# A change to a kernel

A Trainium2 kernel in Tile. Each change is traced through the code before it is run; then its result is given, and at the end why.

## The inputs

From the reference program:

~~~python
D_MODEL = 1024
BATCH = 1
SEQ = 512
DEPTH = 2
F_WIDTH = D_MODEL
F_GROUP_DIM = 128
F_GROUPS = F_WIDTH // F_GROUP_DIM
RET_HEADS = 4
RET_DK = D_MODEL // RET_HEADS
RET_DV = D_MODEL // RET_HEADS
RET_QK = RET_HEADS * RET_DK
RET_V = RET_HEADS * RET_DV
CHUNK = 128
ROPE_BASE = 10000.0
DECAY_OFFSET_FWD = 0.0
DECAY_OFFSET_BWD = 0.5
D_FF = 2816
CONV_WIDTH = 3
N_MOD = 6
EPS = 1e-6
IN_SIZES = (F_WIDTH, RET_QK, RET_QK, RET_V, RET_V, D_MODEL, D_MODEL)
D_IN = F_WIDTH + 2 * RET_QK + 2 * RET_V + 2 * D_MODEL
DEPTH_2 = 1
CTX_LEN = 256
GRID_W = 64
N_MOD_2 = 9
M_HEADS = 4
M_HD = 128
M_W = M_HEADS * M_HD
CONV_W = 3
POOL_WINDOWS = (2, 4, 8, 16)
POOL_GROUPS = len(POOL_WINDOWS)
POOL_W = 512
POOL_GW = POOL_W // POOL_GROUPS
MIX_W = M_W + POOL_W
M_COLS = 3 * M_W + 4 * M_HEADS
IN_COLS = M_COLS + POOL_W
_drawn_inputs = setup_inputs
def setup_inputs(seed=0):
    out = dict(first_inputs(seed))
    for name, value in second_inputs(seed + 1).items():
        if name != "x":
            out[name + "_2"] = value
    return out
def setup_inputs(seed=0):
    import zlib
    import numpy as np
    out = dict(_drawn_inputs(seed))
    spreads = {}
    factors = {'norm1_g': 6.387,
     'norm2_g': 5.009,
     'conv_b': 5.343,
     'conv_b_2': 3.691,
     'i_bias_2': 8.0,
     'head_norm_2': 4.978}
    for name, (base, spread) in spreads.items():
        noise = np.random.default_rng([zlib.crc32(name.encode()), seed]).standard_normal(out[name].shape)
        drawn = base * np.exp(spread * noise) if base else spread * noise
        out[name] = __import__('jax').numpy.asarray(drawn.astype(out[name].dtype))
    for name, factor in factors.items():
        out[name] = (out[name] * factor).astype(out[name].dtype)
    return out
~~~

## The kernel

This version passes the check below. Parts that the changes do not touch are left out, as marked.

~~~python
import math
from contextlib import ExitStack
import numpy as np
import concourse.bass as bass
import concourse.tile as tile
from concourse import mybir
from concourse._compat import with_exitstack
from concourse.masks import make_identity
F32 = mybir.dt.float32
F32R = mybir.dt.float32r
BF16 = mybir.dt.bfloat16
I32 = mybir.dt.int32
AF = mybir.ActivationFunctionType
ALU = mybir.AluOpType
PSUM = bass.MemoryType.PSUM
P = 128
D = 1024
KD = D // P
S = 512
DEPTH = 2
DFF = 2816
NPAIR = DFF // P
HEADS = 4
CTX = 256
T2 = CTX + S
EPS = 1e-6
GROUPS1 = [(0, 5), (5, 10), (10, 16), (16, 22)]
GROUPS2 = [(0, 4), (4, 8), (8, 12), (12, 16), (16, 22)]
GROUPS3 = [(0, 6), (6, 12), (12, 18), (18, 22)]
HALVES = [(0, 256), (256, 512)]
RGUESS = 1596981248.0
RA, RB, RC, RD = -3.957985960161154, 4.58417016965793, -0.8428823065236795, 1.486394837158597
LEAD = 0.3741598747514828
WMAX = 1056
COLS = [
# ... lines 36 to 40 left out
COFF = {}
# ... lines 42 to 45 left out
NCOLS = _o
@with_exitstack
def tile_two_blocks(ctx: ExitStack, tc: tile.TileContext, I, out):
    nc = tc.nc
    pe, act, dve, pool_e, sp = nc.tensor, nc.scalar, nc.vector, nc.gpsimd, nc.sync
    cst = ctx.enter_context(tc.tile_pool(name="cst", bufs=1))
    xp = ctx.enter_context(tc.tile_pool(name="xp", bufs=1))
    wp = ctx.enter_context(tc.tile_pool(name="wp", bufs=4))
    hp = ctx.enter_context(tc.tile_pool(name="hp", bufs=8))
    tp = ctx.enter_context(tc.tile_pool(name="tp", bufs=6))
    crs = ExitStack()
    crp = crs.enter_context(tc.tile_pool(name="crp", bufs=1, side="right"))
    pp = ctx.enter_context(tc.tile_pool(name="pp", bufs=6, space=PSUM))
    sp_ = ctx.enter_context(tc.tile_pool(name="spp", bufs=2, space=PSUM))
    uid = [0]
    def nm(s):
        uid[0] += 1
        return f"{s}_{uid[0]}"
    def T(n=S, tag="t", pool=None, dt=F32, p=P, bufs=None):
        t = (pool or tp).tile([p, n], dt, tag=tag, name=nm(tag), bufs=bufs)
        return t
    def PS(n=S, tag="mm"):
        pool = pp if tag == "mm" else sp_
        return pool.tile([P, 512], F32, tag=tag, name=nm(tag))[:, :n]
    def f(ap):
        return ap.bitcast(F32)
    ident = cst.tile([P, P], F32, name="ident")
    make_identity(nc, ident)
    identL = cst.tile([P, P], F32, name="identL")
    dve.tensor_scalar(identL, ident, LEAD, None, op0=ALU.mult)
    meanc = cst.tile([P, 3], F32, name="meanc")
# ... lines 77 to 79 left out
    zero = cst.tile([1, P], BF16, name="zero")
    dve.memset(zero, 0.0)
    def col(name, i):
        o = COFF[name] + i
        return cols[:, o:o + 1]
    bgq = []
    bgr = [0.0, 0.0]
    def wload(src, n, p=P, eng=None):
        raw = wp.tile([P, WMAX], F32, tag="raw", name=nm("raw"), bufs=4)
        sp.dma_start(raw[:p, :n], src)
        w = wsplit(raw[:p, :n], n, p, eng)
        bgr[0] += bgr[1]
        while bgr[0] >= 1.0:
            bgr[0] -= 1.0
            if bgq:
                bgq.pop(0)()
        return w
    def wsplit(raw, n, p=P, eng=None):
        hi = wp.tile([P, WMAX], F32R, tag="whi", name=nm("whi"))
        lo = wp.tile([P, WMAX], F32R, tag="wlo", name=nm("wlo"))
        act.activation(hi[:p, :n], raw, AF.Copy)
        (eng or dve).tensor_tensor(lo[:p, :n], raw, f(hi[:p, :n]), op=ALU.subtract)
        return hi[:p, :n], lo[:p, :n]
    def whold(src, n, slots):
        raw = wp.tile([P, WMAX], F32, tag="raw", name=nm("raw"), bufs=4)
        sp.dma_start(raw[:, :n], src)
        hi, lo = slots()
        act.activation(hi, raw[:, :n], AF.Copy)
        dve.tensor_tensor(lo, raw[:, :n], f(hi), op=ALU.subtract)
        return hi, lo
    def wk(w, k, width=P):
        return w[0][:, k * width:(k + 1) * width], w[1][:, k * width:(k + 1) * width]
    def split(src, hi, lo, eng=None):
        act.activation(hi, src, AF.Copy)
        (eng or dve).tensor_tensor(lo, src, f(hi), op=ALU.subtract)
    def mm(outs, ws, first=True, last=True):
        n = len(ws)
        for k, (wh, wl) in enumerate(ws):
            for ps, r in outs:
                pe.matmul(ps, lhsT=wh, rhs=r[k][0], start=first and k == 0, stop=False)
                pe.matmul(ps, lhsT=wh, rhs=r[k][1], start=False, stop=False)
            for ps, r in outs:
                pe.matmul(ps, lhsT=wl, rhs=r[k][0], start=False, stop=last and k == n - 1)
    def rsqrt_small(m, n, tag="sy"):
# ... lines 124 to 139 left out
        return y
    def mean_sq(parts, n):
        nt = n // P
        pm = PS(nt, "sm")
        pe.matmul(pm, lhsT=zero, rhs=zero[:, 0:nt], start=True, stop=False)
        for i, (sq, mc) in enumerate(parts):
            for t in range(nt):
                pe.matmul(pm[:, t:t + 1], lhsT=sq[:, t * P:(t + 1) * P], rhs=meanc[:, mc:mc + 1],
                          start=False, stop=i == len(parts) - 1 and t == nt - 1)
        return pm
    def bcast(y, n):
        pr = PS(n, "sm")
        for t in range(n // P):
            pe.matmul(pr[:, t * P:(t + 1) * P], lhsT=y[:, t:t + 1].to_broadcast([P, P]), rhs=identL,
                      start=True, stop=True)
        return pr
    def rstd_bcast(parts, n):
        return bcast(rsqrt_small(mean_sq(parts, n), n // P), n)
    def sumsq(tiles, n, scale=None, tail=2, na=1):
        both = T() if scale else T(S, "acc", bufs=1)
        parts = [both[:, i * n:(i + 1) * n] for i in range(na)]
# ... lines 161 to 177 left out
    def cut(tiles, c):
        return [t[:, c[0]:c[1]] for t in tiles]
    def hslots(n, tags=("hh", "hl"), pool=None):
        return [((pool or hp).tile([P, n], F32R, tag=tags[0], name=nm(tags[0]), bufs=8),
                 (pool or hp).tile([P, n], F32R, tag=tags[1], name=nm(tags[1]), bufs=8)) for _ in range(KD)]
    def scale_shift(tiles, R, G, SH, h, c):
        n = c[1] - c[0]
        for k, t in enumerate(tiles):
            hi, lo = h[k][0][:, c[0]:c[1]], h[k][1][:, c[0]:c[1]]
            tt = T()[:, :n]
            dve.scalar_tensor_tensor(tt, t, G(k), R, op0=ALU.mult, op1=ALU.mult)
            act.activation(hi, tt, AF.Identity, bias=SH(k))
            dve.scalar_tensor_tensor(lo, tt, SH(k), f(hi), op0=ALU.add, op1=ALU.subtract)
    def norm_part(tiles, c, G, SH, h, tail=1):
        xs = cut(tiles, c)
        R = rstd_bcast(sumsq(xs, c[1] - c[0], tail=tail), c[1] - c[0])
        scale_shift(xs, R, G, SH, h, c)
    def silu_row(src, pool):
        b = pool.tile([P, D], F32, tag="crow", name=nm("crow"))
        sg = wp.tile([P, WMAX], F32, tag="raw", name=nm("csig"), bufs=4)[:, :D]
        sp.dma_start(b, src.to_broadcast([P, D]))
        act.activation(sg, b, AF.Sigmoid)
        dve.tensor_tensor(b, b, sg, op=ALU.mult)
        return b
    def modcols(src, dsts, idx, raws=None):
        for n_, i in enumerate(idx):
            if raws:
                raw = raws[n_]
            else:
                raw = wp.tile([P, WMAX], F32, tag="raw", name=nm("ada"), bufs=4)
                sp.dma_start(raw[:, :D], src[i])
            for vec, dst, lim in dsts:
                if i >= lim:
                    continue
                junk = T(D, dt=BF16)
                dve.scalar_tensor_tensor(junk, raw[:, :D], 1.0, vec, op0=ALU.mult, op1=ALU.mult,
                                         accum_out=dst[:, i:i + 1])
    def drain_bg(rate):
        while bgq:
            bgq.pop(0)()
        bgr[1] = rate
    def mcols(r, c):
        return [(hi[:, c[0]:c[1]], lo[:, c[0]:c[1]]) for hi, lo in r]
    def mtiles(srcs, rhs, parts, ws=None):
        ws = ws or [wload(s_, D) for s_ in srcs]
        pss = [PS() for _ in srcs]
        for c in parts:
            for w, ps in zip(ws, pss):
                mm([(ps[:, c[0]:c[1]], mcols(rhs, c))], [wk(w, k) for k in range(KD)])
        return pss
    def head_ws(up, nh):
        return {(j, half): wload(up[half * NPAIR + j], D, eng=pool_e) for j in range(nh) for half in (0, 1)}
    def ffn(segs, up, down, groups, act_fn, sink, fp, bufs, heads, tails, hold=True,
            ws=None, start=None, before_tail=None):
        order = []
        for j in range(NPAIR):
            order.append(("p", 0, j))
            for gi, (a, b) in enumerate(groups[:-1]):
                if min(b + 2, NPAIR) - 1 == j:
                    order.append(("d", gi, 0))
        hid = {}
        nh, hparts = heads
        first = {}
        ws = ws or head_ws(up, nh)
        ws = {jh: [wk(w, k) for k in range(KD)] for jh, w in ws.items()}
        xs_ = ExitStack()
        xw = None
        for j, half in [(j, half) for j in range(nh) for half in (0, 1)]:
            if (j, half) not in ws:
                xw = xw or xs_.enter_context(tc.tile_pool(name=nm("dw"), bufs=1, side="right"))
                raw = wp.tile([P, WMAX], F32, tag="raw", name=nm("raw"), bufs=4)
                sp.dma_start(raw[:, :D], up[half * NPAIR + j])
                ws[j, half] = []
                for i in (0, 1):
                    hl = [xw.tile([P, S], F32R, name=nm("dw")) for _ in (0, 1)]
                    split(raw[:, i * S:(i + 1) * S], *hl, eng=pool_e)
                    ws[j, half] += [wk(hl, k) for k in range(4)]
        for si, c in hparts:
            for j in range(nh):
                for half in (0, 1):
                    if (j, half, si) not in first:
                        first[j, half, si] = PS(segs[si][0])
                    mm([(first[j, half, si][:, c[0]:c[1]], mcols(segs[si][1], c))],
                       ws[j, half])
        xs_.close()
        if start:
            start()
        for kind, gi, j in order:
            if kind == "p":
                if j < nh:
                    pss = [[first[j, half, si] for si in range(len(segs))] for half in (0, 1)]
                else:
                    pss = [[PS(n) for n, _ in segs] for _ in (0, 1)]
                    for half in (0, 1):
                        w = wload(up[half * NPAIR + j], D)
                        mm([(pss[half][si], h) for si, (n, h) in enumerate(segs)],
                           [wk(w, k) for k in range(KD)])
                hid[j] = []
                for si, (n, h) in enumerate(segs):
                    hi = fp.tile([P, n], F32R, tag=f"dh{si}", name=nm("dh"), bufs=bufs)
                    lo = fp.tile([P, n], F32R, tag=f"dl{si}", name=nm("dl"), bufs=bufs)
                    v = act_fn(pss[0][si], pss[1][si], j, n)
                    split(v, hi, lo)
                    hid[j].append((hi, lo))
            else:
                a, b = groups[gi]
                for m in range(KD):
                    w = wload(down[m][:, a * P:b * P], (b - a) * P)
                    outs = [(PS(n), [hid[j][si] for j in range(a, b)]) for si, (n, h) in enumerate(segs)]
                    mm(outs, [wk(w, k) for k in range(b - a)])
                    for si, (n, h) in enumerate(segs):
                        sink(si, m, outs[si][0], (0, n), gi == 0)
        a, b = groups[-1]
        nb = (b - a) * P
        held = []
        hs_ = ExitStack()
        if hold:
            tw = hs_.enter_context(tc.tile_pool(name=nm("tw"), bufs=8))
            held = [whold(down[m][:, a * P:b * P], nb,
                          lambda: [tw.tile([P, nb], F32R, tag=t_, name=nm(t_)) for t_ in ("twh", "twl")])
                    for m in range(KD)]
        if before_tail:
            before_tail()
        for si, c, after in tails:
            for m in range(KD):
                w = held[m] if hold else wload(down[m][:, a * P:b * P], nb, eng=pool_e if si else dve)
                ps = PS(c[1] - c[0])
                mm([(ps, mcols([hid[j][si] for j in range(a, b)], c))], [wk(w, k) for k in range(b - a)])
                sink(si, m, ps, c, False)
            after(c)
        hs_.close()
    crow = silu_row(I["c"], crp)
    x = [xp.tile([P, S], F32, tag=f"x{k}", name=f"x{k}") for k in range(KD)]
    for k in range(KD):
        sp.dma_start(x[k], I["xT"][:, k * S:(k + 1) * S])
    sts = ExitStack()
    stp = sts.enter_context(tc.tile_pool(name="stp", bufs=6, side="right"))
    def ada_load(i):
        t = stp.tile([P, D], F32, tag="ada", name=nm("ada"))
        sp.dma_start(t, I["adaT"][0][i])
        return t
    ada = {i: ada_load(i) for i in (8, 0)}
    cols = cst.tile([P, NCOLS], F32, name="cols")
    sp.dma_start(cols, I["cols"])
    mods = []
    for l in range(DEPTH):
        raw = cst.tile([P, 48], F32, name=f"modr{l}")
        mod = cst.tile([P, 48], F32, name=f"mod{l}")
        g1 = cst.tile([P, 16], F32, name=f"gm{l}")
        mods.append((raw, mod, g1))
    def mod1(l, idx, raws=None):
        modcols(I["adaT"][l], [(crow, mods[l][0], 48)], idx, raws)
    def fin1(l, a, b):
        raw, mod, gm = mods[l]
        o = COFF["adab"] + l * 48
        dve.tensor_tensor(mod[:, a:b], raw[:, a:b], cols[:, o + a:o + b], op=ALU.add)
        for c0, gname, dst in ((8, "n1g", 0), (32, "n2g", 8)):
            if a <= c0 < b:
                go = COFF[gname] + l * 8
                dve.scalar_tensor_tensor(gm[:, dst:dst + 8], mod[:, c0:c0 + 8], 1.0,
                                         cols[:, go:go + 8], op0=ALU.add, op1=ALU.mult)
    def token_mix(l, h, after, before_tail, ws, mo, mp):
        raw, mod, gm = mods[l]
        win = I["winT"][l]
        yr = []
        with tc.tile_pool(name=f"ret{l}", bufs=1) as rp:
            cosT = rp.tile([P, S], F32, name=nm("cosT"))
            sinT = rp.tile([P, S], F32, name=nm("sinT"))
            sp.dma_start(cosT, I["rope_c"])
            sp.dma_start(sinT, I["rope_s"])
            def qk_of(hd):
                srcs = [win[8 + 2 * hd], win[9 + 2 * hd], win[16 + 2 * hd], win[17 + 2 * hd]]
                if hd == 0 and l == 0:
                    return hq["qk0"]
                if hd == 0:
                    return mtiles(srcs, h, HALVES, ws)
                return mtiles(srcs[:2], h, [(0, S)]) + mtiles(srcs[2:], h, [(0, S)])
            def yr_slot():
                return [mp.tile([P, S], F32R, tag=t_, name=nm(t_), bufs=8) for t_ in ("yrh", "yrl")]
            pend = []
            def rot(pss, nme):
                r = []
                for e in (0, 1):
                    m1, m2 = T(), T()
                    dve.tensor_tensor(m1, pss[0], cosT if e == 0 else sinT, op=ALU.mult)
                    dve.tensor_tensor(m2, pss[1], sinT if e == 0 else cosT, op=ALU.mult)
                    dve.tensor_tensor(m1, m1, m2, op=ALU.subtract if e == 0 else ALU.add)
                    hi = rp.tile([P, S], F32R, tag=f"{nme}h{e}", name=nm(nme))
                    lo = rp.tile([P, S], F32R, tag=f"{nme}l{e}", name=nm(nme))
                    split(m1, hi, lo)
                    r.append((hi, lo))
                return r
            def qk_rot(hd, qq=None):
                qk = qq + mtiles([win[16 + 2 * hd], win[17 + 2 * hd]], h, [(0, S)]) if qq else qk_of(hd)
                return rot(qk[:2], "q"), rot(qk[2:], "k")
            q, kk = qk_rot(0)
            for hd in range(HEADS):
                dm = rp.tile([P, 896], F32, tag="dm", name=nm("dm"))
# ... lines 376 to 378 left out
                for lt in range(4):
# ... lines 380 to 390 left out
                    hi = rp.tile([P, 256], F32R, tag="vh", name=nm("vh"), bufs=4)
                    lo = rp.tile([P, 256], F32R, tag="vl", name=nm("vl"), bufs=4)
# ... lines 393 to 398 left out
                def scores(lt):
                    ps = PS()
                    mm([(ps, q)], [(kk[e][0][:, lt * P:(lt + 1) * P], kk[e][1][:, lt * P:(lt + 1) * P])
                                   for e in (0, 1)])
                    t = T()
                    dve.tensor_tensor(t, ps, dm[:, 384 - P * lt:896 - P * lt], op=ALU.mult)
                    hi = rp.tile([P, S], F32R, tag="ph", name=nm("ph"), bufs=3)
                    lo = rp.tile([P, S], F32R, tag="pl", name=nm("pl"), bufs=3)
                    split(t, hi, lo)
                    return hi, lo
                def values(lt, pr):
                    for e in (0, 1):
                        mm([(py[e], [pr])], [(vt[lt][0][:, e * P:(e + 1) * P], vt[lt][1][:, e * P:(e + 1) * P])],
                           first=lt == 0, last=lt == 3)
                sg, prs = [], []
                for e in (0, 1):
# ... lines 415 to 421 left out
                    s_ = rp.tile([P, S], F32, tag=f"sg{e}", name=nm("sg"))
# ... lines 423 to 435 left out
                acc = rp.tile([P, S], F32, tag="acc", name=nm("acc"))
# ... lines 437 to 448 left out
                def norm_head(acc=acc, yg=yg):
                    R = rstd_bcast([(acc, 1)], S)
                    for e in (0, 1):
                        hi, lo = yr_slot()
                        dve.tensor_tensor(yg[e], yg[e], R, op=ALU.mult)
                        split(yg[e], hi, lo)
                        yr.append((hi, lo))
# ... lines 456 to 458 left out
        pq = mo.enter_context(tc.tile_pool(name=f"pq{l}", bufs=1))
        with tc.tile_pool(name=f"fou{l}", bufs=1) as fp:
            gt_ = fp.tile([P, 317], F32, name=nm("dftg"))
            sp.dma_start(gt_, I["dft_g"])
            tabs = []
            for n_ in ("dft_c", "dft_s"):
                raw = wp.tile([P, WMAX], F32, tag="raw", name=nm("raw"), bufs=4)
                sp.dma_start(raw[:, :516], I[n_])
                hi = fp.tile([P, 516], F32R, name=nm("tbh"))
                lo = fp.tile([P, 516], F32R, name=nm("tbl"))
                split(raw[:, :516], hi, lo)
                tabs.append((hi, lo))
            asp = [[fp.tile([P, 8, 2], F32R, name=nm("asp")) for _ in (0, 1)] for st in (0, 1)]
            first_s = fp.tile([P, 8, 2], F32, name=nm("firsts"))
            def seq(outs, src, tab):
                mm([(outs, [(tab[0][:, st * 258:(st + 1) * 258], tab[1][:, st * 258:(st + 1) * 258])
                            for st in (0, 1)])], src)
            def split_bias(ps, bias, p):
                hi = pq.tile([P, 258], F32R, name=nm("pqh"))
                lo = pq.tile([P, 258], F32R, name=nm("pql"))
                if bias is None:
                    split(ps, hi[:p], lo[:p])
                else:
                    act.activation(hi[:p], ps, AF.Identity, bias=bias)
                    dve.scalar_tensor_tensor(lo[:p], ps, bias, f(hi[:p]), op0=ALU.add, op1=ALU.subtract)
                return hi[:p], lo[:p]
            for half in (0, 1):
                uc = fp.tile([P, 4, 258], F32, tag="uc", name=nm("uc"))
                Ue, Uo = [], []
                for g in range(4):
# ... lines 489 to 492 left out
                    ue = fp.tile([P, 256], F32, tag="ue", name=nm("ue"), bufs=5)
                    uo = fp.tile([P, 256], F32, tag="uo", name=nm("uo"), bufs=5)
# ... lines 495 to 499 left out
                for st in (0, 1):
# ... lines 501 to 507 left out
                    for dst, c0 in ((Ac, 0), (As, 65)):
                        hi = fp.tile([P, 4, 63], F32R, tag="ah", name=nm("ah"), bufs=4)
                        lo = fp.tile([P, 4, 63], F32R, tag="al", name=nm("al"), bufs=4)
# ... lines 511 to 517 left out
                first = fp.tile([P, 2], F32, tag="first", name=nm("first"), bufs=2)
# ... lines 519 to 529 left out
            first = fp.tile([P, 2], F32, tag="first", name=nm("first"), bufs=2)
# ... lines 531 to 534 left out
        with tc.tile_pool(name=f"mrg{l}", bufs=1) as gp:
            mg = []
            for m in range(8):
                rw = wp.tile([P, WMAX], F32, tag="raw", name=nm("rwf"), bufs=4)
# ... lines 539 to 543 left out
                wfs = gp.tile([16, P], F32, tag="wfs", name=nm("wfs"), bufs=1)
                sp.dma_start(wfs, I["wfS"][l, m])
                wfsh = gp.tile([16, P], F32R, tag="wfsh", name=nm("wfsh"), bufs=1)
                wfsl = gp.tile([16, P], F32R, tag="wfsl", name=nm("wfsl"), bufs=1)
# ... lines 548 to 572 left out
                hi = gp.tile([P, S], F32R, name=nm("mgh"))
                lo = gp.tile([P, S], F32R, name=nm("mgl"))
                split(sa, hi, lo)
                mg.append((hi, lo))
            def out_part(m, w, k0, c):
                ps = PS(c[1] - c[0])
                mm([(ps, mcols(mg[k0:k0 + 4], c))], [wk(w, k) for k in range(4)])
                dve.scalar_tensor_tensor(x[m][:, c[0]:c[1]], ps, mod[:, 16 + m:17 + m],
                                         x[m][:, c[0]:c[1]], op0=ALU.mult, op1=ALU.add)
            for m in range(8):
                out_part(m, wload(I["woutT"][l, m][:, 0:512], 512), 0, (0, S))
            held = [whold(I["woutT"][l, m][:, 512:1024], 512,
                          lambda: [mp.tile([P, S], F32R, tag=t_, name=nm(t_), bufs=8) for t_ in ("yrh", "yrl")])
                    for m in range(8)]
            before_tail()
            for c in HALVES:
                for m in range(8):
                    out_part(m, held[m], 4, c)
                after(c)
        mo.close()
    def conv(ps, wname, bname, wi, bi, n, taps):
        t = T()[:, :n]
        act.activation(t, ps, AF.Identity, bias=col(bname, bi), scale=col(wname, taps[1] + wi))
        dve.scalar_tensor_tensor(t[:, 1:n], ps[:, 0:n - 1], col(wname, taps[0] + wi), t[:, 1:n],
                                 op0=ALU.mult, op1=ALU.add)
        dve.scalar_tensor_tensor(t[:, 0:n - 1], ps[:, 1:n], col(wname, taps[2] + wi), t[:, 0:n - 1],
                                 op0=ALU.mult, op1=ALU.add)
        return t
    c2rows = []
    m2r = cst.tile([P, 2, 72], F32, name="m2r")
    m2 = cst.tile([P, 2, 72], F32, name="m2")
    G2 = cst.tile([P, 2, 24], F32, name="G2")
    Z2 = cst.tile([P, 2, 24], F32, name="Z2")
    def mod2(i):
        if not c2rows:
            c2rows.append(silu_row(I["c2"], crp))
        if i < 40 and len(c2rows) < 2:
            c2rows.append(silu_row(I["cc"], hq["pool"]))
        modcols(I["wmodT"], [(c2rows[0], m2r[:, 0, :], 72)] + ([(c2rows[1], m2r[:, 1, :], 40)] if i < 40 else []), [i])
    hq = {}
    def n1(l):
        raw, mod, gm = mods[l]
        hq["h"] = hslots(S)
        return lambda c: norm_part(x, c, lambda k: gm[:, k:k + 1], lambda k: mod[:, k:k + 1], hq["h"])
    def n2(l):
        raw, mod, gm = mods[l]
        hq["h"] = hslots(S)
        return lambda c: norm_part(x, c, lambda k: gm[:, 8 + k:9 + k], lambda k: mod[:, 24 + k:25 + k], hq["h"])
# ... lines 621 to 637 left out
    fgG = cst.tile([P, 8], F32, name="fgG")
    later = []
    def between(c):
        n = c[1] - c[0]
        nt = n // P
# ... lines 643 to 647 left out
        xs = cut(x, c)
# ... lines 649 to 656 left out
        r1 = rsqrt_small(p1s, nt, "r1_")
        scale_shift(xs, R12, lambda k: fgG[:, k:k + 1], lambda k: m2[:, 0, k:k + 1], hq["h"], c)
        later.append((xs, r1, n))
    def start0(mp):
# ... lines 661 to 669 left out
        R = rstd_bcast([(acc, 0)], S)
        h = hq["h"] = hslots(S)
        win = I["winT"][0]
        wks, pss = [], []
        def first_w(m):
            w = wload(win[m], D, eng=pool_e if m % 2 else dve)
            wks.append([wk(w, k) for k in range(KD)])
        def held_w(m):
            rw = wp.tile([P, WMAX], F32, tag="raw", name=nm("raw"), bufs=4)
            sp.dma_start(rw[:, :D], win[m])
            ks = []
            for j in (0, 1):
                hi, lo = (mp.tile([P, S], F32R, tag=t_, name=nm(t_), bufs=8) for t_ in ("yrh", "yrl"))
                split(rw[:, j * S:(j + 1) * S], hi, lo)
                ks += [wk((hi, lo), k) for k in range(4)]
            wks.append(ks)
# ... lines 686 to 690 left out
        for k in range(KD):
# ... lines 692 to 704 left out
            for i in (8 + k, k):
                dve.tensor_tensor(mod[:, i:i + 1], raw[:, i:i + 1], cols[:, o + i:o + i + 1], op=ALU.add)
            dve.scalar_tensor_tensor(gm[:, k:k + 1], mod[:, 8 + k:9 + k], 1.0, col("n1g", k),
                                     op0=ALU.add, op1=ALU.mult)
            tt = T()
            dve.scalar_tensor_tensor(tt, x[k], gm[:, k:k + 1], R, op0=ALU.mult, op1=ALU.mult)
            act.activation(h[k][0], tt, AF.Identity, bias=mod[:, k:k + 1])
            dve.scalar_tensor_tensor(h[k][1], tt, mod[:, k:k + 1], f(h[k][0]), op0=ALU.add, op1=ALU.subtract)
            for i, w in enumerate(wks):
                if len(pss) == i:
                    pss.append(PS())
                for j in range(k if i < 4 or k > 2 else 0, k + 1 if i < 4 or k > 1 else 0):
                    mm([(pss[i], h[j:j + 1])], [w[j]], first=j == 0, last=j == KD - 1)
        hq["qk0"], hq["g0"] = pss[:4], pss[4:]
        sts.close()
    for l in range(DEPTH):
        raw, mod, gm = mods[l]
        mo = ExitStack()
        mp = mo.enter_context(tc.tile_pool(name=f"mix{l}", bufs=1))
        if l == 0:
            start0(mp)
            for i in range(16, 24):
                bgq.append(lambda i=i: mod1(0, [i]))
            bgq.append(lambda: fin1(0, 16, 24))
            for i in range(24, 48):
                bgq.append(lambda i=i: mod1(0, [i]))
            bgq.append(lambda: fin1(0, 24, 48))
            bgr[1] = 0.6
        else:
            for i in range(40, 72):
                bgq.append(lambda i=i: mod2(i))
            bgr[1] = 0.5
        h = hq["h"]
        nxt = [None]
        def after_mix(c):
            if nxt[0] is None:
                nxt[0] = n2(l)
            nxt[0](c)
        nextw = {}
        def before_mix_tail():
            drain_bg(0.0)
            nextw["ffn"] = head_ws(I["upT"][l], 2)
        token_mix(l, h, after_mix, before_mix_tail, hq.get("ws"), mo, mp)
        h = hq["h"]
        def start_ffn():
            if l == 0:
                for i in range(48):
                    bgq.append(lambda i=i: mod1(1, [i]))
                bgq.append(lambda: fin1(1, 0, 48))
            else:
                for i in range(40):
                    bgq.append(lambda i=i: mod2(i))
            bgr[1] = 0.8 if l == 0 else 0.68
        def before_ffn_tail():
            drain_bg(0.0)
            if l == 0:
                hq["ws"] = [wload(I["winT"][1][m], D) for m in (8, 9, 16, 17)]
            else:
                hq["ws"] = head_ws(I["up2T"][0], 2)
        def geglu(pa, pb, j, n):
            taps = [l * 132 + i * 44 for i in range(3)]
            a = conv(pa, "convw", "convb", j, l * 44 + j, n, taps)
            b = conv(pb, "convw", "convb", 22 + j, l * 44 + 22 + j, n, taps)
            act.activation(a, a, AF.Gelu)
            dve.tensor_tensor(a, a, b, op=ALU.mult)
            return a
        def sink1(si, m, ps, c, first):
            dve.scalar_tensor_tensor(x[m][:, c[0]:c[1]], ps, mod[:, 40 + m:41 + m], x[m][:, c[0]:c[1]],
                                     op0=ALU.mult, op1=ALU.add)
        nx = [None]
        def after_ffn(c):
            if l == 0:
                if nx[0] is None:
                    nx[0] = n1(1)
                nx[0](c)
            else:
                between(c)
        hd_ = (3, [(0, c) for c in HALVES])
        with tc.tile_pool(name=f"ffn{l}", bufs=1) as fp:
            hq["pool"] = fp
            ffn([(S, h)], I["upT"][l], I["downT"][l], GROUPS1, geglu, sink1, fp, 8,
                hd_, [(0, c, after_ffn) for c in HALVES], ws=nextw["ffn"], start=start_ffn,
                before_tail=before_ffn_tail)
    def pre(tiles, c, w_, j, h):
        norm_part(tiles, c, lambda k: G2[:, w_, 8 * j + k:8 * j + k + 1],
                  lambda k: m2[:, w_, 24 * j + k:24 * j + k + 1], h)
    def post(tiles, zt, c, w_, j, tail=2, on_dve=()):
        n = c[1] - c[0]
        zs, xs = cut(zt, c), cut(tiles, c)
        R = rstd_bcast(sumsq(zs, n, tail=tail), n)
        for k in range(KD):
            dve.scalar_tensor_tensor(zs[k], zs[k], Z2[:, w_, 8 * j + k:8 * j + k + 1], R,
                                     op0=ALU.mult, op1=ALU.mult)
            (dve if k in on_dve else pool_e).tensor_tensor(xs[k], xs[k], zs[k], op=ALU.add)
    def swiglu(pa, pb, j, n):
        s_ = T()[:, :n]
        act.activation(s_, pa, AF.Sigmoid)
        dve.tensor_tensor(s_, s_, pa, op=ALU.mult)
        dve.tensor_tensor(s_, s_, pb, op=ALU.mult)
        return s_
    def sink2(zs):
        def go(si, m, ps, c, first):
            zz = zs[si][m][:, c[0]:c[1]]
            if first:
                act.activation(zz, ps, AF.Copy)
            else:
                dve.tensor_tensor(zz, zz, ps, op=ALU.add)
        return go
    CC = (0, CTX)
    crs.close()
    cps = ExitStack()
    cp = cps.enter_context(tc.tile_pool(name="ctxp", bufs=1, side="right"))
    xcs = ExitStack()
    xcp = xcs.enter_context(tc.tile_pool(name="xcp", bufs=1, side="right"))
    xc = [xcp.tile([P, CTX], F32, name=f"xc{k}") for k in range(KD)]
    for k in range(KD):
        sp.dma_start(xc[k], I["ctxT"][:, k * CTX:(k + 1) * CTX])
    hc = hslots(CTX, ("ch", "cl"), cp)
    pre(xc, CC, 1, 0, hc)
    for xs, r1, n in later:
        R1 = bcast(r1, n)
        for k in range(KD):
            dve.scalar_tensor_tensor(xs[k], xs[k], col("fing", k), R1, op0=ALU.mult, op1=ALU.mult)
    h = hq["h"]
    hn2 = [None]
    hc2 = hslots(CTX, ("ch", "cl"), cp)
    zcs = ExitStack()
    zcp = zcs.enter_context(tc.tile_pool(name="zcp", bufs=1, side="right"))
    z = [zcp.tile([P, S], F32, name=nm("z")) for k in range(KD)]
    zc = [zcp.tile([P, CTX], F32, name=nm("zc")) for k in range(KD)]
    with tc.tile_pool(name="ffa", bufs=1) as fp:
        def lat_end(c):
            if hn2[0] is None:
                hn2[0] = hslots(S)
            post(x, z, c, 0, 0)
            pre(x, c, 0, 1, hn2[0])
        def ctx_end(c):
            post(xc, zc, c, 1, 0)
        ffn([(S, h), (CTX, hc)], I["up2T"][0], I["down2T"][0], GROUPS2, swiglu, sink2([z, zc]), fp, 6,
            (2, [(0, HALVES[0]), (0, HALVES[1]), (1, CC)]),
            [(0, HALVES[0], lat_end), (0, HALVES[1], lat_end), (1, CC, ctx_end)], hold=False, ws=hq["ws"])
    zcs.close()
    h, hc = hn2[0], hc2
    with tc.tile_pool(name="ml", bufs=1) as mp, tc.tile_pool(name="ml2", bufs=1) as mp2:
        rows = mp.tile([36, 2], F32, name="rowc")
        sp.dma_start(rows, I["rowc"])
        dmk = mp.tile([P, 2, P], F32, name="dmk")
        sp.dma_start(dmk, I["dmk2"])
        wq = mp.tile([P, 4, P], F32, name="wq")
        wkk = mp.tile([P, 4, P], F32, name="wkk")
        sp.dma_start(wq, I["wq"])
        sp.dma_start(wkk, I["wk"])
        va = [mp.tile([P, 4, 130], F32, name=f"va{t}") for t in range(6)]
        gt = mp.tile([P, 6, 2, 36], F32, name="gt")
# ... lines 859 to 861 left out
        aT = mp.tile([P, 6, 36], F32, name="aT")
        eT = mp.tile([P, 4, 36], F32, name="eT")
        Mh = mp.tile([36, S], F32R, name="Mh")
        Ml = mp.tile([36, S], F32R, name="Ml")
        idr = mp.tile([36, 36], F32R, name="idr")
        act.activation(idr, ident[:36, :36], AF.Copy)
        so = [mp2.tile([P, S], F32, name=nm("so")) for _ in range(4)]
        us = [mp2.tile([P, T2], F32, name=nm("us")) for _ in range(4)]
        mixp = [None] * 8
        def mix_slot(m):
            mixp[m] = (hp.tile([P, S], F32R, tag="hh", name=nm("mxh"), bufs=8),
                       hp.tile([P, S], F32R, tag="hl", name=nm("mxl"), bufs=8))
            return mixp[m]
        def lhs(t, k):
            if t < 2:
                return tuple(a[:, t * P:(t + 1) * P] for a in hc[k])
            return tuple(a[:, (t - 2) * P:(t - 1) * P] for a in h[k])
# ... lines 879 to 895 left out
        def pool_out(g):
            ps = PS()
            pe.matmul(ps, lhsT=wpl[:, g, :], rhs=pools[g], start=True, stop=True)
            t = T()
            act.activation(t, ps, AF.Identity, scale=col("pscale", g))
            split(t, *mix_slot(4 + g))
# ... lines 902 to 912 left out
        gp = pls.enter_context(tc.tile_pool(name="poolp", bufs=1))
        wpl = gp.tile([P, 4, P], F32, name="wpl")
        sp.dma_start(wpl, I["wpool"])
        pools = []
        for g, win in enumerate((2, 4, 8, 16)):
# ... lines 918 to 920 left out
            u = gp.tile([P, S], F32, tag="pu", name=nm("pu"), bufs=4)
            act.activation(u, ps, AF.Copy)
            lo, hi = win // 2, win - 1 - win // 2
            rc = gp.tile([P, S], F32, tag="rc", name=nm("rc"))
            sp.dma_start(rc, I["rcnt"][g])
            a = gp.tile([P, 8, 80], F32, tag="pa", name=nm("pa"))
            pool_e.memset(a, 0.0)
            pool_e.tensor_copy(a[:, :, lo:lo + 64], u.rearrange("p (r c) -> p r c", r=8))
            b = gp.tile([P, 24, 64], F32, tag="pb", name=nm("pb"))
# ... lines 930 to 945 left out
        ga, gb, gc = [us[m][0:36] for m in (3, 2, 1)]
        segs = ((0, CTX), (CTX, T2))
        for dst, gi in ((ga, 0), (gb, 1)):
            for t0, nt in ((0, 2), (2, 4)):
# ... lines 950 to 955 left out
                act.activation(dst[32:36, c], ps[32:36, ::-1], AF.Identity, bias=rows[32:36, gi:gi + 1])
        dve.scalar_tensor_tensor(gc, gb, -1.0, gb, op0=ALU.mult, op1=ALU.max)
        act.activation(gc, gc, AF.Exp, scale=-1.0)
        act.activation(gc, gc, AF.Ln, bias=1.0)
        dve.scalar_tensor_tensor(gc, gb, 0.0, gc, op0=ALU.min, op1=ALU.subtract)
        dve.tensor_tensor_scan(gb, gc, gc, 0.0, op0=ALU.add, op1=ALU.bypass)
        dve.tensor_tensor(ga, ga, gb, op=ALU.subtract)
        dve.tensor_tensor_scan(gc, ga, ga, 0.0, op0=ALU.max, op1=ALU.max)
        dve.tensor_tensor(gb, gb, gc, op=ALU.add)
        act.activation(gb, gb, AF.Exp, scale=-1.0)
        def natural(dst, src):
            dve.tensor_copy(dst[0:32], src[0:32])
            for a, b in segs:
                dve.tensor_copy(dst[32:36, a:b], src[32:36, a:b][:, ::-1])
        for o_, ps in zip(so, mtiles([I["win2T"][4 + m] for m in range(4)], h, [(0, S)])):
            act.activation(o_, ps, AF.Sigmoid)
        natural(us[0][0:36], gc)
        split(us[0][0:36, CTX:T2], Mh, Ml)
        natural(gc, ga)
        pt1 = PS(216, "sm")
        for t in range(6):
            pe.matmul(pt1[:, t * 36:(t + 1) * 36], lhsT=gc[:, t * P:(t + 1) * P], rhs=ident[:36, :36],
                      start=True, stop=True)
        dve.tensor_copy(aT.rearrange("p t r -> p (t r)"), pt1)
        natural(ga, gb)
        pt2 = PS(144, "sm")
        for t in range(4):
            pe.matmul(pt2[:, t * 36:(t + 1) * 36], lhsT=ga[:, (t + 2) * P:(t + 3) * P],
                      rhs=ident[:36, :36], start=True, stop=True)
        dve.tensor_copy(eT.rearrange("p t r -> p (t r)"), pt2)
        for m in range(4):
            pool_out(m)
            w = wload(I["win2T"][m], D)
            pl, pc = PS(), PS(CTX)
            mm([(pl, h), (pc, hc)], [wk(w, k) for k in range(KD)])
            for ps, a, b in ((pc, 0, CTX), (pl, CTX, T2)):
                t = conv(ps, "convw2", "convb2", m, m, b - a, [0, 4, 8])
                s_ = T()[:, :b - a]
                act.activation(s_, t, AF.Sigmoid)
# ... lines 995 to 997 left out
        zx = mp2.tile([P, S], F32, name="zx")
        with tc.tile_pool(name="hd", bufs=1) as gp:
            def ex_tiles(hd):
                if hd % 2:
                    return [gp.tile([P, S], F32, tag="ex", name=nm("ex"), bufs=12) for _ in range(12)]
                both = [wp.tile([P, WMAX], F32R, tag=t_, name=nm("exw")) for _ in range(3) for t_ in ("whi", "wlo")]
                return [f(b_[:, j * S:(j + 1) * S]) for b_ in both for j in (0, 1)]
            def head_in(hd):
                q = gp.tile([P, S], F32, tag="q", name=nm("q"), bufs=2)
                kt = gp.tile([P, T2], F32, tag="k", name=nm("k"), bufs=2)
                ps = PS()
                pe.matmul(ps, lhsT=wq[:, hd, :], rhs=us[hd][:, CTX:T2], start=True, stop=True)
                act.activation(q, ps, AF.Copy)
                for a, b in ((0, CTX), (CTX, T2)):
# ... lines 1012 to 1056 left out
            def head_sum(hd, ex):
                hn = gp.tile([P, 4, P], F32, tag="hn", name=nm("hn"), bufs=2)
# ... lines 1059 to 1084 left out
            def head_out(hd, hn):
                pt = PS()
                for t in range(4):
                    pe.matmul(pt[:, t * P:(t + 1) * P], lhsT=hn[:, t, :], rhs=identL, start=True, stop=True)
                t_ = T()
                dve.scalar_tensor_tensor(t_, pt, col("hnorm", hd), so[hd], op0=ALU.mult, op1=ALU.mult)
                split(t_, *mix_slot(hd))
# ... lines 1092 to 1098 left out
            sk = sink2([z])
            def out_part(m, w, k0, c):
                ps = PS(c[1] - c[0])
                mm([(ps, mcols(mixp[k0:k0 + 4], c))], [wk(w, k) for k in range(4)])
                sk(0, m, ps, c, k0 == 4)
            for m in range(KD):
                out_part(m, wload(I["wout2T"][m][:, 512:1024], 512), 4, (0, S))
                if m == 2:
                    head_out(3, hn)
        with tc.tile_pool(name="wo", bufs=1) as gp:
            held = [whold(I["wout2T"][m][:, 0:512], 512,
                          lambda: [gp.tile([P, S], F32R, tag=t_, name=nm(t_), bufs=8) for t_ in ("woh", "wol")])
                    for m in range(KD)]
            headw = head_ws(I["up2T"][1], 2)
            hlast = [(hp.tile([P, S], F32R, tag="hh", name=nm("hh"), bufs=8),
                      hp.tile([P, S], F32R, tag="hl", name=nm("hl"), bufs=8)) for _ in range(4)] + mixp[0:4]
            for c in HALVES:
                for m in range(KD):
                    out_part(m, held[m], 0, c)
                post(x, z, c, 0, 1)
                pre(x, c, 0, 2, hlast)
    zp = ctx.enter_context(tc.tile_pool(name="zp", bufs=1))
    z = [zp.tile([P, S], F32, name=nm("z")) for k in range(KD)]
    def finish(c):
        post(x, z, c, 0, 2, on_dve=(1, 3, 5, 7) if c[0] else ())
        for k in range(KD):
            (sp if k % 2 else act).dma_start(out[:, k * S + c[0]:k * S + c[1]], x[k][:, c[0]:c[1]])
    with tc.tile_pool(name="ffb", bufs=1) as fp:
        ffn([(S, hlast)], I["up2T"][1], I["down2T"][1], GROUPS3, swiglu, sink2([z]), fp, 8,
            (3, [(0, c) for c in HALVES]), [(0, c, finish) for c in HALVES], ws=headw)
def _consts():
    c = {}
# ... lines 1131 to 1157 left out
        def cnt(n):
            t = np.arange(n)
            return np.minimum(t + hi, n - 1) - np.maximum(t - lo, 0) + 1.0
# ... lines 1161 to 1163 left out
def _mt(w):
    K, M = w.shape
    return w.reshape(K // P, P, M // P, P).transpose(2, 1, 0, 3).reshape(M // P, P, K)
def _colp(v):
    return v.reshape(-1, P).T
# ... lines 1169 to 1191 left out
    r1 = wf[:, :, :, 1:64]
# ... lines 1193 to 1195 left out
    ws = i["w_fourier"].reshape(DEPTH, 8, P, D)[:, :, [0, 64], :]
# ... lines 1197 to 1215 left out
def kernel(**inputs):
# ... lines 1217 to 1221 left out
    for name, a in arrays.items():
        aps[name] = nc.dram_tensor(name, a.shape, mybir.dt.from_np(a.dtype), kind="ExternalInput").ap()
    out = nc.dram_tensor("out", (P, KD * S), F32, kind="ExternalOutput").ap()
# ... lines 1225 to 1230 left out
~~~

## The check

Each version is built for the chip and then run in the instruction-level simulator with its race detector on. The run must end, and the outputs must be finite and agree with the reference within bounds. A version can fail by a data race, a semaphore race, a deadlock, NaN or inf, wrong values, a read of memory that it has not written, or a refusal by the build. The simulator fills memory that was never written with NaN and refuses most reads of bytes that still belong to an earlier tile. Tile gives a tile its slot at its first write; tiles of one tag take their slots in the order in which the code first writes them, while other ready work may be reordered; a deadlock over slots is found when the kernel is built.

## Change 1, to the kernel above

~~~diff
--- before.py
+++ after.py
@@ -218,17 +218,20 @@
         bgr[1] = rate
     def mcols(r, c):
         return [(hi[:, c[0]:c[1]], lo[:, c[0]:c[1]]) for hi, lo in r]
-    def mtiles(srcs, rhs, parts, ws=None):
+    def mtiles(srcs, rhs, parts, ws=None, mid=None):
         ws = ws or [wload(s_, D) for s_ in srcs]
         pss = [PS() for _ in srcs]
         for c in parts:
             for w, ps in zip(ws, pss):
                 mm([(ps[:, c[0]:c[1]], mcols(rhs, c))], [wk(w, k) for k in range(KD)])
+                if mid and ps is pss[1]:
+                    mid()
+                    mid = None
         return pss
     def head_ws(up, nh):
         return {(j, half): wload(up[half * NPAIR + j], D, eng=pool_e) for j in range(nh) for half in (0, 1)}
     def ffn(segs, up, down, groups, act_fn, sink, fp, bufs, heads, tails, hold=True,
-            ws=None, start=None, before_tail=None):
+            ws=None, start=None, before_tail=None, mid=None, defer=False):
         order = []
         for j in range(NPAIR):
             order.append(("p", 0, j))
@@ -259,6 +262,9 @@
                         first[j, half, si] = PS(segs[si][0])
                     mm([(first[j, half, si][:, c[0]:c[1]], mcols(segs[si][1], c))],
                        ws[j, half])
+                if mid:
+                    mid()
+                    mid = None
         xs_.close()
         if start:
             start()
@@ -298,14 +304,33 @@
                     for m in range(KD)]
         if before_tail:
             before_tail()
-        for si, c, after in tails:
+        pend = None
+        for ti, (si, c, after) in enumerate(tails):
+            def tail_ws(m):
+                return held[m] if hold else wload(down[m][:, a * P:b * P], nb, eng=pool_e if si else dve)
+            def tail_mm(m, w, ps, k0, k1):
+                mm([(ps, mcols([hid[j][si] for j in range(a + k0, a + k1)], c))],
+                   [wk(w, k) for k in range(k0, k1)], first=k0 == 0, last=k1 == b - a)
+            early = {}
+            if ti == 0:
+                for m in range(4):
+                    early[m] = tail_ws(m), PS(c[1] - c[0])
+                    tail_mm(m, *early[m], 0, b - a - 1)
             for m in range(KD):
-                w = held[m] if hold else wload(down[m][:, a * P:b * P], nb, eng=pool_e if si else dve)
-                ps = PS(c[1] - c[0])
-                mm([(ps, mcols([hid[j][si] for j in range(a, b)], c))], [wk(w, k) for k in range(b - a)])
+                if m == 4 and pend:
+                    pend()
+                if m in early:
+                    w, ps = early[m]
+                    tail_mm(m, w, ps, b - a - 1, b - a)
+                else:
+                    w, ps = tail_ws(m), PS(c[1] - c[0])
+                    tail_mm(m, w, ps, 0, b - a)
                 sink(si, m, ps, c, False)
-            after(c)
+            pend = lambda after=after, c=c: after(c)
         hs_.close()
+        if defer:
+            return pend
+        pend()
     crow = silu_row(I["c"], crp)
     x = [xp.tile([P, S], F32, tag=f"x{k}", name=f"x{k}") for k in range(KD)]
     for k in range(KD):
@@ -336,7 +361,7 @@
                 go = COFF[gname] + l * 8
                 dve.scalar_tensor_tensor(gm[:, dst:dst + 8], mod[:, c0:c0 + 8], 1.0,
                                          cols[:, go:go + 8], op0=ALU.add, op1=ALU.mult)
-    def token_mix(l, h, after, before_tail, ws, mo, mp):
+    def token_mix(l, h, after, before_tail, ws, mo, mp, mid=None):
         raw, mod, gm = mods[l]
         win = I["winT"][l]
         yr = []
@@ -350,7 +375,7 @@
                 if hd == 0 and l == 0:
                     return hq["qk0"]
                 if hd == 0:
-                    return mtiles(srcs, h, HALVES, ws)
+                    return mtiles(srcs, h, HALVES, ws, mid)
                 return mtiles(srcs[:2], h, [(0, S)]) + mtiles(srcs[2:], h, [(0, S)])
             def yr_slot():
                 return [mp.tile([P, S], F32R, tag=t_, name=nm(t_), bufs=8) for t_ in ("yrh", "yrl")]
@@ -585,11 +610,14 @@
                           lambda: [mp.tile([P, S], F32R, tag=t_, name=nm(t_), bufs=8) for t_ in ("yrh", "yrl")])
                     for m in range(8)]
             before_tail()
-            for c in HALVES:
-                for m in range(8):
-                    out_part(m, held[m], 4, c)
-                after(c)
+            for m in range(8):
+                out_part(m, held[m], 4, HALVES[0])
+            for m in range(8):
+                if m == 4:
+                    after(HALVES[0])
+                out_part(m, held[m], 4, HALVES[1])
         mo.close()
+        return lambda: after(HALVES[1])
     def conv(ps, wname, bname, wi, bi, n, taps):
         t = T()[:, :n]
         act.activation(t, ps, AF.Identity, bias=col(bname, bi), scale=col(wname, taps[1] + wi))
@@ -717,6 +745,7 @@
                     mm([(pss[i], h[j:j + 1])], [w[j]], first=j == 0, last=j == KD - 1)
         hq["qk0"], hq["g0"] = pss[:4], pss[4:]
         sts.close()
+    mid = None
     for l in range(DEPTH):
         raw, mod, gm = mods[l]
         mo = ExitStack()
@@ -744,7 +773,7 @@
         def before_mix_tail():
             drain_bg(0.0)
             nextw["ffn"] = head_ws(I["upT"][l], 2)
-        token_mix(l, h, after_mix, before_mix_tail, hq.get("ws"), mo, mp)
+        mid = token_mix(l, h, after_mix, before_mix_tail, hq.get("ws"), mo, mp, mid)
         h = hq["h"]
         def start_ffn():
             if l == 0:
@@ -772,7 +801,7 @@
             dve.scalar_tensor_tensor(x[m][:, c[0]:c[1]], ps, mod[:, 40 + m:41 + m], x[m][:, c[0]:c[1]],
                                      op0=ALU.mult, op1=ALU.add)
         nx = [None]
-        def after_ffn(c):
+        def after_ffn(c, l=l, nx=nx):
             if l == 0:
                 if nx[0] is None:
                     nx[0] = n1(1)
@@ -782,9 +811,9 @@
         hd_ = (3, [(0, c) for c in HALVES])
         with tc.tile_pool(name=f"ffn{l}", bufs=1) as fp:
             hq["pool"] = fp
-            ffn([(S, h)], I["upT"][l], I["downT"][l], GROUPS1, geglu, sink1, fp, 8,
-                hd_, [(0, c, after_ffn) for c in HALVES], ws=nextw["ffn"], start=start_ffn,
-                before_tail=before_ffn_tail)
+            mid = ffn([(S, h)], I["upT"][l], I["downT"][l], GROUPS1, geglu, sink1, fp, 8,
+                      hd_, [(0, c, after_ffn) for c in HALVES], ws=nextw["ffn"], start=start_ffn,
+                      before_tail=before_ffn_tail, mid=mid, defer=True)
     def pre(tiles, c, w_, j, h):
         norm_part(tiles, c, lambda k: G2[:, w_, 8 * j + k:8 * j + k + 1],
                   lambda k: m2[:, w_, 24 * j + k:24 * j + k + 1], h)
@@ -820,11 +849,13 @@
     for k in range(KD):
         sp.dma_start(xc[k], I["ctxT"][:, k * CTX:(k + 1) * CTX])
     hc = hslots(CTX, ("ch", "cl"), cp)
-    pre(xc, CC, 1, 0, hc)
-    for xs, r1, n in later:
-        R1 = bcast(r1, n)
-        for k in range(KD):
-            dve.scalar_tensor_tensor(xs[k], xs[k], col("fing", k), R1, op0=ALU.mult, op1=ALU.mult)
+    def mid2(rest=mid):
+        rest()
+        pre(xc, CC, 1, 0, hc)
+        for xs, r1, n in later:
+            R1 = bcast(r1, n)
+            for k in range(KD):
+                dve.scalar_tensor_tensor(xs[k], xs[k], col("fing", k), R1, op0=ALU.mult, op1=ALU.mult)
     h = hq["h"]
     hn2 = [None]
     hc2 = hslots(CTX, ("ch", "cl"), cp)
@@ -842,7 +873,7 @@
             post(xc, zc, c, 1, 0)
         ffn([(S, h), (CTX, hc)], I["up2T"][0], I["down2T"][0], GROUPS2, swiglu, sink2([z, zc]), fp, 6,
             (2, [(0, HALVES[0]), (0, HALVES[1]), (1, CC)]),
-            [(0, HALVES[0], lat_end), (0, HALVES[1], lat_end), (1, CC, ctx_end)], hold=False, ws=hq["ws"])
+            [(0, HALVES[0], lat_end), (0, HALVES[1], lat_end), (1, CC, ctx_end)], hold=False, ws=hq["ws"], mid=mid2)
     zcs.close()
     h, hc = hn2[0], hc2
     with tc.tile_pool(name="ml", bufs=1) as mp, tc.tile_pool(name="ml2", bufs=1) as mp2:
@@ -972,22 +1003,22 @@
         natural(us[0][0:36], gc)
         split(us[0][0:36, CTX:T2], Mh, Ml)
         natural(gc, ga)
-        pt1 = PS(216, "sm")
-        for t in range(6):
-            pe.matmul(pt1[:, t * 36:(t + 1) * 36], lhsT=gc[:, t * P:(t + 1) * P], rhs=ident[:36, :36],
-                      start=True, stop=True)
-        dve.tensor_copy(aT.rearrange("p t r -> p (t r)"), pt1)
         natural(ga, gb)
-        pt2 = PS(144, "sm")
-        for t in range(4):
-            pe.matmul(pt2[:, t * 36:(t + 1) * 36], lhsT=ga[:, (t + 2) * P:(t + 3) * P],
-                      rhs=ident[:36, :36], start=True, stop=True)
-        dve.tensor_copy(eT.rearrange("p t r -> p (t r)"), pt2)
+        def by_token(src, dst, t0, nt):
+            pt = PS(36 * nt, "sm")
+            for t in range(nt):
+                pe.matmul(pt[:, t * 36:(t + 1) * 36], lhsT=src[:, (t0 + t) * P:(t0 + t + 1) * P],
+                          rhs=ident[:36, :36], start=True, stop=True)
+            dve.tensor_copy(dst.rearrange("p t r -> p (t r)"), pt)
         for m in range(4):
             pool_out(m)
             w = wload(I["win2T"][m], D)
             pl, pc = PS(), PS(CTX)
             mm([(pl, h), (pc, hc)], [wk(w, k) for k in range(KD)])
+            if m == 0:
+                by_token(gc, aT, 0, 6)
+            elif m == 1:
+                by_token(ga, eT, 2, 4)
             for ps, a, b in ((pc, 0, CTX), (pl, CTX, T2)):
                 t = conv(ps, "convw2", "convb2", m, m, b - a, [0, 4, 8])
                 s_ = T()[:, :b - a]
@@ -1112,11 +1143,16 @@
             headw = head_ws(I["up2T"][1], 2)
             hlast = [(hp.tile([P, S], F32R, tag="hh", name=nm("hh"), bufs=8),
                       hp.tile([P, S], F32R, tag="hl", name=nm("hl"), bufs=8)) for _ in range(4)] + mixp[0:4]
-            for c in HALVES:
-                for m in range(KD):
-                    out_part(m, held[m], 0, c)
+            def out_end(c):
                 post(x, z, c, 0, 1)
                 pre(x, c, 0, 2, hlast)
+            for m in range(KD):
+                out_part(m, held[m], 0, HALVES[0])
+            for m in range(KD):
+                if m == 4:
+                    out_end(HALVES[0])
+                out_part(m, held[m], 0, HALVES[1])
+            out_end(HALVES[1])
     zp = ctx.enter_context(tc.tile_pool(name="zp", bufs=1))
     z = [zp.tile([P, S], F32, name=nm("z")) for k in range(KD)]
     def finish(c):
~~~

### Trace

**Step 1. The hunks in order.**
- `mtiles` gains `mid`, called once after the first-part matmuls into `pss[1]`.
- `ffn` gains `mid` and `defer`. `mid` runs inside the first `hparts` entry, after its first pair (j=0).
- The `ffn` tail: four "early" PSUM tiles (pool `pp`, tag mm, 6 slots) take all but the last contraction block. `after` of a tail runs at `m == 4` of the next tail, and the last one is returned or called.
- `token_mix` passes `mid` on, runs `after(HALVES[0])` at `m == 4` of the second half, and returns the second `after`.
- The depth loop threads `mid`, and `after_ffn` binds `l` and `nx`.
- `mid2` wraps the rest of `between`, `pre(xc…)` and the `later` scaling.
- `by_token` moves the two transposes into the m loop (us[1], us[3], aT, eT, tag sm).
- `out_end` moves in the `wo` section (z, x, hlast).

**Step 2. Split accumulation in the tail.** Does each bank still get one start and the right blocks? For GROUPS1, `a, b` = 16, 22. Early call: k0=0, k1=5, `hid[16..20]`, weights k 0..4; `mm` sets start on k=0 and no stop. Final call: k0=5, k1=6, `hid[21]`, weight 5; `first` is False and `last` is True. Inside `mm`, `r[k]` is indexed from 0 over the shortened list, so it matches the shortened `ws`. For GROUPS3 the last group is (18, 22): blocks 18..20, then 21.

Four groups are open at once, and the Trainium skill's PSUM page warns that a second `first_mm` in the same bank × quadrant clears the first group's bits. `PS` returns a slice of a [P, 512] F32 tile, one whole 2 KiB bank, so the four live tiles sit in four banks.

**Step 3. PSUM slots with early tiles.** Can six slots jam? Pair j=21 holds 2 tiles with one segment, plus 4 early: 6. With two segments (GROUPS2) pair 21 holds 4, so early tiles 2 and 3 need a slot that swiglu of pair 21 frees. That swiglu depends only on pair 21's matmuls, which come earlier. Early matmuls read blocks up to 20, and the last call reads `hid[21]`, made from the pair tiles. In the m loop, m=0 finishes early[0] and `sink` frees it, so m=4 finds a slot. There is no cycle.

**Step 4. Weight slots with `hold=False`.** Tags whi, wlo and raw have 4 buffers. Early loads m=0..3 keep four whi/wlo pairs until the four final matmuls. The fifth `wload` comes at m=4, after all four finals in the code. That ffn has no `before_tail`, so nothing else stays in wp. For the held ffns the tail weights live in `tw`, while `before_tail`, where one is given, fills the four wp slots; `after_ffn`, `finish` and `after_mix` show no `wload` in their printed lines. It fits, exactly.

`tail_ws` and `tail_mm` close over `si` and `c`, but are called only in the same iteration. `pend` binds `after` and `c` as defaults.

**Step 5. `ffn` with `mid`.** Is the second half of h written before it is read? In ffn0, hparts are (0, (0,256)) and (0, (256,512)). The first trip fills columns 0:256 of six banks (nh=3). After the first pair (j=0) of that trip, `mid()` is called: it is `after(HALVES[1])`, i.e. `nxt[0](c)`, which writes h[:, 256:512]. The second trip reads those. The printed norm path uses only tag "sm" for PSUM, so the mm pool does not block it. On the second trip `start=True` clears the bank's bits, but the first 256 columns are finished and their data stays.

`after_mix` reads `l` and `nxt` late, but is called within the same l iteration. `hq["h"]` is set by `n2(l)` at the HALVES[0] call inside `token_mix`, so `h = hq["h"]` afterwards gets the new tiles. Its mod columns 24..47 are ready, since `before_mix_tail` drains the queue first.

**Step 6. `mtiles` with `mid`, at l=1.** The deferred `after_ffn(HALVES[1])` has l=0 and its own nx through the defaults; without them it would see l=1. `nx[0]` was set by the HALVES[0] call at m=4 of ffn0's second tail, so hq["h"] is already n1's when the l=1 trip takes `h`. `mid` runs after pss[0] and pss[1] took columns 0:256; pss[2] and pss[3] follow, and then the second half reads 256:512, written by then. `ps is pss[1]` compares the same list object, and `mid = None` stops a second call. At l=0 the `qk0` branch returns without `mid`, which is None there. ffn0 has closed `tw` and its pool, but the deferred work uses tp, hp and the sm pool, which stay open.

**Step 7. `mid2`.** `crs.close()` now precedes `between(HALVES[1])`. Does that call need crp? crp holds c and c2 rows, read by `modcols`; all `mod2` items are drained in `before_ffn_tail` and before. `between` is partly left out; its printed tail uses fgG, m2, `hq["h"]` and `later`. `rest()` comes first in `mid2`, so `later` has both entries before the loop scales x. hparts are latent half 0, with `mid2` after its first pair, then latent half 1, context: hc is written by `pre(xc…)` before its read. `hc2`'s tile() calls now precede hc's writes in code, but slots go by first write, and hc is written first. The rebinding of `hc` comes after the call.

**Step 8. In-place x and z.** In token_mix, `out_part` on columns 256:512 alternates with a norm reading 0:256; disjoint. In the `HALVES[0]` calls of `lat_end` and `finish`, `post` rescales z columns of the finished half, while the sink adds to the other half. The final `pend()` runs with its z tiles still allocated: `zcs.close()` follows the ffn.

**Step 9. `by_token`.** ga, gb, gc are us[3], us[2], us[1] rows 0:36. `natural(gc, ga)` then `natural(ga, gb)` keeps the order. The transpose of gc is at m=0, the one of ga at m=1. If the left-out lines 995–997 write us[m], us[1] is overwritten after the m=0 read, and us[3] only at m=3. us[0] was already split into Mh and Ml. Offsets match: 0..5 into 216 columns, 2..5 into 144. aT and eT appear in no printed line of the loop except as destinations.

**Step 10. `wo`.** `hlast[4..7]` is `mixp[0..3]`, also the rhs of `out_part`. `out_end(HALVES[0])` writes columns 0:256 after all eight first-half products; those at m=4..7 still to come read 256:512. `out_end(HALVES[1])` is last. hlast's four new tiles take slots of mixp[4..7], whose reads ended in the k0=4 products. `z` is rebound only afterwards.

**Step 11. Weighing.** No fault was found. The riskiest new access is the deferred write of h[:, 256:512], which lands before the second-half matmuls. It is closed by `if mid: mid()` preceding the next `hparts` trip, with Tile ordering the read behind the write. The remaining doubt lies in the left-out part of `between`. The forecast is a pass.

Verdict before the run: it passes the check (chance of passing: 85 in 100).

### Result

The version passed the check. It also gave the right result on a Trainium2 chip.

## Why change 1 passed

A near version read memory that it had not written, or went out of bounds:

~~~text
RuntimeError: Attempt to read data for sbuf tensor hh_3063_15491 (id: 2590) accessed memory that's potentially conflicting with
  - hh_2475_12313 (line 181, id: 2092)
~~~

From that version to this one:

~~~diff
--- before.py
+++ after.py
@@ -850,9 +850,11 @@
         sp.dma_start(xc[k], I["ctxT"][:, k * CTX:(k + 1) * CTX])
     hc = hslots(CTX, ("ch", "cl"), cp)
-    pre(xc, CC, 1, 0, hc)
-    for xs, r1, n in later:
-        R1 = bcast(r1, n)
-        for k in range(KD):
-            dve.scalar_tensor_tensor(xs[k], xs[k], col("fing", k), R1, op0=ALU.mult, op1=ALU.mult)
+    def mid2(rest=mid):
+        rest()
+        pre(xc, CC, 1, 0, hc)
+        for xs, r1, n in later:
+            R1 = bcast(r1, n)
+            for k in range(KD):
+                dve.scalar_tensor_tensor(xs[k], xs[k], col("fing", k), R1, op0=ALU.mult, op1=ALU.mult)
     h = hq["h"]
     hn2 = [None]
@@ -872,5 +874,5 @@
         ffn([(S, h), (CTX, hc)], I["up2T"][0], I["down2T"][0], GROUPS2, swiglu, sink2([z, zc]), fp, 6,
             (2, [(0, HALVES[0]), (0, HALVES[1]), (1, CC)]),
-            [(0, HALVES[0], lat_end), (0, HALVES[1], lat_end), (1, CC, ctx_end)], hold=False, ws=hq["ws"])
+            [(0, HALVES[0], lat_end), (0, HALVES[1], lat_end), (1, CC, ctx_end)], hold=False, ws=hq["ws"], mid=mid2)
     zcs.close()
     h, hc = hn2[0], hc2
~~~

The easiest break was the half that `ffn` now hands back. With `defer=True` the last tail's `after` is not called but returned. At l=1 that is `between(HALVES[1])`, whose printed end runs `scale_shift` into `hq["h"]` columns 256:512 and `later.append`. Only `def mid2(rest=mid)` with `rest()`, passed as `mid=mid2`, runs it, after the first pair (j=0) of the (0, 256) trip and before the (256, 512) trip.

The near version lacks both lines. There the returned closure is never called, so the first context-layer `ffn` reads columns 256:512 of tiles whose second half nothing wrote. Its message says a read of `hh_3063_15491` met bytes conflicting with `hh_2475_12313`. These are most likely the new `h` tile and the slot's earlier holder; the message names no column or instruction. `later` would also have held one entry, leaving half of x unscaled by `fing` (not run separately).

The rule is the check's own: most reads of bytes still belonging to an earlier tile are refused. That the closure is never called comes from the code.

The trace in hindsight. The forecast was right, and steps 5 and 7 decided it: `mid` precedes the second `hparts` trip, and "`rest()` comes first in `mid2`" puts both entries in `later`. Recounted: six head banks for nh=3, blocks 16..20 then 21, four early tiles plus two pair tiles, 216 and 144 columns all hold.

Step 7 rested on the left-out part of `between`, and step 9 on left-out lines, with an "if". The pass settles both for the simulator: crp closing early did no harm, and the transposes at m=0 and m=1 read intact data. The chip run also gave the right result. The trace did not spell out what happens if nobody calls the returned closure.

To carry over. When a helper begins to return its last step instead of running it, follow every returned closure to the line that calls it, and check that the call comes before the first read of what it writes.
